# A change to a kernel

A Trainium2 kernel in raw Bass. Each change is traced through the code before it is run; then its result is given, and at the end why.

## The inputs

From the reference program:

~~~python
D_MODEL = 1024
BATCH = 1
SEQ = 256
DEPTH = 1
DEC_BATCH = 8
DEC_SEQ = 4
PAST_LEN = 2048
PAGE_SIZE = 128
N_META = 16
CHUNK = 64
EPS = 1e-6
H_A = 8
DK_A = 128
DV_A = 128
CONV_W = 4
CONV_CH = 2 * H_A * DK_A + H_A * DV_A
H_B = 4
DK_B = 128
DV_B = 256
GATE_RANK = 16
GATE_TAU = 16.0
N_GROUPS = 4
EXPERTS_PER_GROUP = 8
N_EXPERTS = N_GROUPS * EXPERTS_PER_GROUP
TOP_K_FINE = 2
D_FF_E = 256
COL_SIZES = (CONV_CH, H_A * DV_A, H_A, H_A, H_B * DK_B, H_B * DK_B, H_B * DV_B, H_B * DV_B, GATE_RANK, D_MODEL, D_MODEL)
IN_COLS = sum(COL_SIZES)
kernel_name = 'hybrid_gdn_gla_hmoe_step'
F32 = jnp.float32
_drawn_inputs = setup_inputs
def setup_inputs(seed: int = 0) -> dict:
    key = jax.random.key(seed)
    ks = jax.random.split(key, 32)
    def nrm(i, shape, scale):
        return jax.random.normal(ks[i], shape, F32) * scale
    dt = jnp.exp(jax.random.uniform(ks[10], (DEPTH, H_A), F32, minval=float(np.log(1e-3)), maxval=float(np.log(1e-1))))
    return {
        'x_prompt': nrm(0, (BATCH, SEQ, D_MODEL), 1.0),
        'x_sample': nrm(1, (DEC_BATCH, DEC_SEQ, D_MODEL), 1.0),
        'state_delta': nrm(2, (DEPTH, DEC_BATCH, H_A, DK_A, DV_A), 0.1),
        'state_conv': nrm(3, (DEPTH, DEC_BATCH, CONV_W - 1, CONV_CH), 1.0),
        'state_gla': nrm(4, (DEPTH, DEC_BATCH, H_B, DK_B, DV_B), 0.5),
        'meta_tokens': nrm(5, (N_META, D_MODEL), 1.0),
        'norm_mix': 1.0 + nrm(6, (DEPTH, D_MODEL), 0.02),
        'w_in': nrm(7, (DEPTH, D_MODEL, IN_COLS), D_MODEL ** -0.5),
        'conv_w': nrm(8, (DEPTH, CONV_W, CONV_CH), CONV_W ** -0.5),
        'a_log': jnp.log(jax.random.uniform(ks[9], (DEPTH, H_A), F32, minval=1.0, maxval=16.0)),
        'dt_bias': dt + jnp.log(-jnp.expm1(-dt)),
        'norm_a': 1.0 + nrm(11, (DEPTH, DV_A), 0.02),
        'gla_gate_up': nrm(12, (DEPTH, GATE_RANK, H_B * DK_B), GATE_RANK ** -0.5),
        'gla_gate_bias': nrm(13, (DEPTH, H_B * DK_B), 0.1),
        'norm_b': 1.0 + nrm(14, (DEPTH, DV_B), 0.02),
        'w_proj_a': nrm(15, (DEPTH, H_A * DV_A, D_MODEL), (H_A * DV_A) ** -0.5),
        'w_proj_b': nrm(16, (DEPTH, H_B * DV_B, D_MODEL), (H_B * DV_B) ** -0.5),
        'w_out': nrm(17, (DEPTH, D_MODEL, D_MODEL), D_MODEL ** -0.5),
        'norm_ffn': 1.0 + nrm(18, (DEPTH, D_MODEL), 0.02),
        'router_group_w': nrm(19, (DEPTH, D_MODEL, N_GROUPS), D_MODEL ** -0.5),
        'router_group_b': nrm(20, (DEPTH, N_GROUPS), 0.01),
        'router_expert_w': nrm(21, (DEPTH, D_MODEL, N_EXPERTS), D_MODEL ** -0.5),
        'router_expert_b': nrm(22, (DEPTH, N_EXPERTS), 0.01),
        'expert_w_gate': nrm(23, (DEPTH, N_EXPERTS, D_MODEL, D_FF_E), D_MODEL ** -0.5),
        'expert_w_up': nrm(24, (DEPTH, N_EXPERTS, D_MODEL, D_FF_E), D_MODEL ** -0.5),
        'expert_w_down': nrm(25, (DEPTH, N_EXPERTS, D_FF_E, D_MODEL), D_FF_E ** -0.5),
        'norm_final': 1.0 + nrm(26, (D_MODEL,), 0.02),
    }
def setup_inputs(seed=0):
    import zlib
    import numpy as np
    out = dict(_drawn_inputs(seed))
    spreads = {}
    factors = {'norm_a': 14.441,
     'norm_b': 10.637,
     'router_group_b': 8.0,
     'router_expert_b': 12.597,
     'norm_final': 7.806,
     'norm_ffn': 5.454}
    for name, (base, spread) in spreads.items():
        noise = np.random.default_rng([zlib.crc32(name.encode()), seed]).standard_normal(out[name].shape)
        drawn = base * np.exp(spread * noise) if base else spread * noise
        out[name] = jnp.asarray(drawn.astype(out[name].dtype))
    for name, factor in factors.items():
        out[name] = (out[name] * factor).astype(out[name].dtype)
    return out
~~~

## The kernel

This version passes the check below. Parts that the changes do not touch are left out, as marked.

~~~python
from contextlib import ExitStack
import numpy as np
import concourse.bass as bass
from concourse import mybir
F32 = mybir.dt.float32
F32R = mybir.dt.float32r
I32 = mybir.dt.int32
ALU = mybir.AluOpType
ACT = mybir.ActivationFunctionType
AX = mybir.AxisListType
D = 1024
KB = D // 128
# ... lines 13 to 45 left out
def named(nc, stage, names):
    return {n: nc.alloc_semaphore(f"{stage}_{n}") for n in names.split()}
# ... lines 48 to 54 left out
def bc_mid(ap2, n):
    return ap2.unsqueeze(1).to_broadcast([ap2.shape[0], n, ap2.shape[1]])
def bc_last(ap, n):
    k = len(ap.shape)
    return ap.unsqueeze(k).to_broadcast([*ap.shape, n])
# ... lines 60 to 68 left out
class Core:
    def __init__(self, nc, ctx, i_, o_):
        self.nc, self.ctx, self.i_, self.o_ = nc, ctx, i_, o_
        self.addr, self.views = {}, 0
        def sb(name, shape, dt=F32):
            v = ctx.enter_context(nc.sbuf_tensor(name, shape, dt))
            self.addr[name] = nc.sbuf_base - 4 * int(np.prod(shape[1:]))
            return v
        self.ring = sb("ring", [128, SLOTS, SW])
        self.hT = sb("hT", [128, KB, NT])
        self.hH = self.rounded("hT", 0, KB * NT, KB, NT)
        self.hL = sb("hL", [128, KB, NT], F32R)
        self.oaT = sb("oaT", [128, HA, NT])
        m = self.masks = sb("masks", [128, 21, 128])
        self.ident, self.U, self.SL, self.SU, self.BLK = (m[:, k, :] for k in range(5))
        self.PAIR = [m[:, k, :] for k in range(5, 8)]
        self.GR = m[:, 8:13, :]
        places = m[:, 13:17, :].rearrange("p a b -> p (a b)")
        self.places = places
        self.PLACE = [places[:, 112 * x:112 * x + 112] for x in range(2)]
# ... lines 89 to 94 stand in the diff
        self.at = 0
        self.cnti = sb("cnti", [128, 1], I32)
        self.AR = 24960
        self.arena = sb("arena", [128, self.AR])
        P = self.piece
        self.epsc = P(1)
        self.ss, self.rstd = P(3), P(3)
        self.nm, self.nf = P(8), P(8)
        self.cw = P(CW * NCB, CW, NCB)
        self.na, self.nb = P(1), P(2)
        self.sm = P(48, 3, 16)
        self.t1, self.t2 = P(24, 3, 8), P(24, 3, 8)
        self.beta = P(24, 3, 8)
        self.nbeg = P(24, 3, 8)
        self.gg = P(24, 3, 8)
        self.kw = P(24, 3, 8)
        self.egl = P(16, 2, 8)
        self.egl3, self.gm3 = P(72, 9, 8), P(72, 9, 8)
        self.hrow, self.hbc = P(16), P(16)
        self.rbias = P(36)
        self.psum = [ctx.enter_context(nc.psum_tensor(f"ps{k}", [128, 512], F32)) for k in range(8)]
        self.ring_in = [ctx.enter_context(nc.semaphore(f"ring_in{s}")) for s in range(SLOTS)]
        self.exp_in = [ctx.enter_context(nc.semaphore(f"exp_in{s}")) for s in range(ESLOTS)]
        self.exp_late = [ctx.enter_context(nc.semaphore(f"exp_late{s}")) for s in range(4)]
        self.unit_done = ctx.enter_context(nc.semaphore("unit_done"))
        self.w_hi = ctx.enter_context(nc.semaphore("w_hi"))
        self.w_lo = ctx.enter_context(nc.semaphore("w_lo"))
        self.stored = ctx.enter_context(nc.semaphore("stored"))
        self.LOW = self.rounded("ring", 0, SLOTS * SW, SLOTS, SW)
        self.HQ = [self.rounded("ring", SW * p, SW) for p in (2, 3)]
        self.FIRST_Z = self.carve_r(8480, SW)
        self.last_slots = (self.hT.rearrange("p j t -> p (j t)")[:, 0:SW], self.plain("hL", 0, SW))
        self.w_in = i_["w_in"][0].rearrange("(p j) c -> p j c", j=KB)
    @staticmethod
    def shaped(v, dims):
        if len(dims) == 2:
            return v.rearrange("p (a b) -> p a b", b=dims[1])
        if len(dims) == 3:
            return v.rearrange("p (a b c) -> p a b c", b=dims[1], c=dims[2])
        return v
    def piece(self, n, *dims):
        v = self.small[:, self.at:self.at + n]
# ... lines 137 to 142 left out
    def rounded(self, tensor, off, n, *dims):
        self.views += 1
        v = self.nc.alloc_sbuf_tensor_at(f"rounded{self.views}", [128, n], F32R, offset=self.addr[tensor] + 4 * off)
        return self.shaped(v[:, :], dims)
# ... lines 147 to 150 left out
    def carve_r(self, off, n, *dims):
        assert off + n <= self.AR, (off, n)
        return self.rounded("arena", off, n, *dims)
    def slot8(self, n):
        return self.ring[:, n % SLOTS, :].rearrange("p (j c) -> p j c", j=KB)
    def bank4(self, b, l=128):
        return self.psum[b][:, :].rearrange("p (h t) -> p h t", h=4)[:, :, 0:l]
# ... lines 158 to 198 left out
    def low_part(self, eng, on, n, HI, home=None):
# ... lines 200 to 202 left out
        on.tensor_tensor(self.LOW[:, n % SLOTS, :], self.ring[:, n % SLOTS, :], HI[n % 3] if home is None else home, ALU.subtract).then_inc(self.w_lo, 1)
# ... lines 204 to 232 left out
def front(k):
    nc, i_, o_ = k.nc, k.i_, k.o_
    ident, U, SL, SU, BLK, PAIR, GR = k.ident, k.U, k.SL, k.SU, k.BLK, k.PAIR, k.GR
    U3, SL3, SU3, R03, ones, seg, masks = k.U3, k.SL3, k.SU3, k.R03, k.ones, k.seg, k.masks
    hH, hL, oaT, psum, unit_done, w_in, lrT = k.hH, k.hL, k.oaT, k.psum, k.unit_done, k.w_in, k.lrT
    epsc, ss, rstd, nm, nf, cw, na, nb, sm, t1, t2 = k.epsc, k.ss, k.rstd, k.nm, k.nf, k.cw, k.na, k.nb, k.sm, k.t1, k.t2
    beta, nbeg, gg, kw, egl, egl3, gm3, hrow, hbc, rbias = k.beta, k.nbeg, k.gg, k.kw, k.egl, k.egl3, k.gm3, k.hrow, k.hbc, k.rbias
# ... lines 240 to 249 left out
    HI = [k.carve_r(21376, SW), k.carve_r(A1 + 9216, SW), k.carve_r(11480, SW)]
# ... lines 251 to 255 left out
    WSH, WSL = k.carve_r(23728, KB * 48, KB, 48), k.carve_r(24112, KB * 48, KB, 48)
# ... lines 257 to 288 left out
        sp.dma_start(na, i_["norm_a"][0].rearrange("(p a) -> p a", a=1)).then_inc(s["late_in"], 16)
        for a in range(2):
            sp.dma_start(nb[:, a:a + 1], i_["norm_b"][0, 128 * a:128 * a + 128].rearrange("(p a) -> p a", a=1)).then_inc(s["late_in"], 16)
        sp.dma_start(nf, i_["norm_ffn"][0].rearrange("(p j) -> p j", j=KB)).then_inc(s["late_in"], 16)
        sp.dma_start(rbias[:, 0:4], i_["router_group_b"][0].partition_broadcast(128)).then_inc(s["late_in"], 16)
        sp.dma_start(rbias[:, 4:36], i_["router_expert_b"][0].partition_broadcast(128)).then_inc(s["late_in"], 16)
        sp.wait_ge(s["last_evac"], 6)
        sp.dma_start(o_["conv_p"][0, 0], SCO[0:3, :]).then_inc(k.stored, 16)
        sp.dma_start(o_["conv_s"][0].rearrange("b r c -> (b r) c"), SCO[3:27, :]).then_inc(k.stored, 16)
        sp.wait_ge(s["late_in"], 96)
    @block.gpsimd
    def _(pl):
        link = Chain(pl, s["pool_c"])
        def keep(ap, pattern, base, cm):
            link(nc.gpsimd.affine_select(out=ap, in_=ap, compare_op=ALU.is_ge, fill=0.0, base=base,
                                   pattern=pattern, channel_multiplier=cm))
        def blocks(ap, m):
            v = ap.rearrange("p (a b) -> p a b", b=m)
            n = ap.shape[1] // m
            keep(v, [[-m, n], [0, m]], 0, 1)
# ... lines 309 to 314 stand in the diff
        keep(ident, [[-1, 128]], 0, 1)
        pl.drain().then_inc(s["ident_ready"], 1)
        link(nc.gpsimd.memset(ROW[:, :, :], 1.0))
        keep(ROW, [[1, 16], [-1, 16]], 0, 0)
        keep(ROW, [[-1, 16], [1, 16]], 0, 0)
        pl.drain().then_inc(s["row_ready"], 1)
        link(nc.gpsimd.memset(masks[:, 1:, :], 1.0))
        link(nc.gpsimd.memset(seg[:, :], 1.0))
        keep(U, [[1, 128]], 0, -1)
        keep(SL, [[-1, 128]], -1, 1)
        keep(SU, [[1, 128]], -1, -1)
        blocks(BLK, 16)
        for M, m in zip(PAIR, (16, 32, 64)):
            v = M.rearrange("p (a h b) -> p a h b", h=2, b=m)
            n = 128 // (2 * m)
            keep(v, [[-2 * m, n], [-1000, 2], [0, m]], -m, 1)
            keep(v, [[2 * m, n], [0, 2], [0, m]], 2 * m - 1, -1)
        link(nc.gpsimd.tensor_copy(GR[:, 0, :], U))
        for r, m in ((1, 8), (2, 64), (3, 32), (4, 16)):
            v = GR[:, r, :].rearrange("p (a h b) -> p a h b", h=2, b=m)
            for h, src in ((0, SL), (1, U)):
# ... lines 336 to 341 left out
        link(nc.gpsimd.memset(k.places, 0.0))
        for x in range(2):
            for w in range(2):
                v = k.PLACE[x][:, 64 * (1 - w) + TAIL + 16 * x:64 * (1 - w) + TAIL + 16 * x + 16]
                link(nc.gpsimd.memset(v, 1.0))
                v = v.rearrange("p (g t) -> p g t", t=TS)
                keep(v, [[-32, 4], [-1, TS]], -4 * w, 1)
                keep(v, [[32, 4], [1, TS]], 4 * w, -1)
            v = k.ROWS[x].rearrange("p (g u) -> p g u", u=32)[:, :, 0:TS]
            link(nc.gpsimd.memset(v, 1.0))
            keep(v, [[-4, 4], [-1, TS]], -(TAIL + 16 * x), 1)
            keep(v, [[4, 4], [1, TS]], TAIL + 16 * x, -1)
        for M, src in ((U3, U), (SL3, SL), (SU3, SU)):
            link(nc.gpsimd.tensor_copy(M, src))
            keep(M[:, 0:TAIL], [[0, TAIL]], TAIL - 1, -1)
            v = M[:, TAIL:L[2]].rearrange("p (a b) -> p a b", b=TS)
            keep(v, [[-TS, NB], [0, TS]], -TAIL, 1)
            keep(v, [[TS, NB], [0, TS]], TAIL + TS - 1, -1)
        link(nc.gpsimd.tensor_copy(R03[:, 0:TAIL], GR[:, 1, 0:TAIL]))
        link(nc.gpsimd.tensor_copy(R03[:, TAIL:L[2]], U3[:, TAIL:L[2]]))
# ... lines 362 to 367 stand in the diff
            x = XC[:, b % 3, :]
            nc.gpsimd.tensor_copy(LAST[:, b, 0:3], x[:, TP:TP + 3])
            nc.gpsimd.tensor_copy(LAST[:, b, 3:27].rearrange("p (a r) -> p a r", r=3),
                            x[:, XS:].rearrange("p (a r) -> p a r", r=TS + 3)[:, :, TS:]).then_inc(s["last_ready"], 1)
            if b == 19:
                pl.wait_ge(unit_done, 20)
                nc.gpsimd.memset(RS[:, :], 0.0)
                link(nc.gpsimd.memset(SPREAD[:, :, :], 1.0))
                keep(SPREAD, [[-1, 16], [0, 128]], 0, 1)
                keep(SPREAD, [[1, 16], [0, 128]], 0, -1)
                pl.drain().then_inc(s["spread_ready"], 1)
    @block.scalar
    def _(act):
        link = Chain(act, s["act_c"])
        act.preload_act_table_set(LN_EXP)
        act.wait_ge(s["ident_ready"], 1)
        for c in range(3):
            l = L[c]
            act.wait_ge(s[f"x{c}_in"], (32, 16, 32)[c])
# ... lines 387 to 398 left out
        for r in range(3):
            nc.scalar.activation(XC[:, r, 0:3], ones[:, 0:3], ACT.Copy, scale=0.0)
# ... lines 401 to 408 left out
        def small():
# ... lines 410 to 452 left out
        for b in range(NCB):
# ... lines 454 to 470 left out
            if b == 1:
                small()
# ... lines 473 to 495 left out
    def _(dve):
        link = Chain(dve, s["dve_c"])
# ... lines 498 to 502 left out
        for j in range(KB):
            dve.wait_ge(s["hH_ready"], j + 1)
            nc.vector.scalar_tensor_tensor(hL[:, j, :], psum[TB[j % 4]][:, 0:NT], nm[:, j:j + 1], hH[:, j, :],
                                           ALU.mult, ALU.subtract).then_inc(s["xT_evac"], 1)
        k.low_part(dve, nc.vector, 0, HI)
        dve.wait_ge(s["wsh_ready"], 1)
        nc.vector.tensor_tensor(WSL, wsm, WSH, ALU.subtract).then_inc(s["ws_ready"], 1)
        k.low_part(dve, nc.vector, 1, HI)
        dve.wait_ge(s["par_ready"], 1)
        def gates_in():
            dve.wait_ge(s["small_ready"], 3)
            for c in range(3):
# ... lines 515 to 517 left out
                link(nc.vector.scalar_tensor_tensor(t1[0:l, c, :], t2[0:l, c, :], 2.0, sm[0:l, c, 8:16], ALU.mult, ALU.subtract))
            dve.drain().then_inc(s["g_ready"], 1)
        def gates_out():
            dve.wait_ge(s["g_ready"], 4)
            for c in range(3):
                l = L[c]
                link(nc.vector.tensor_tensor(t2[0:l, c, :], t2[0:l, c, :], t1[0:l, c, :], ALU.add))
                link(nc.vector.scalar_tensor_tensor(gg[0:l, c, :], t2[0:l, c, :], -1.0, hbc[0:l, 0:8], ALU.mult, ALU.mult))
# ... lines 526 to 528 left out
            link(nc.vector.tensor_tensor(gm3[0:48, :, :], bc_mid(gg[0:48, 2, :], 9), bc_last(seg[0:48, :], 8), ALU.mult))
# ... lines 530 to 569 left out
    def _(pe):
        mm = nc.tensor.matmul
# ... lines 572 to 588 left out
        def parameters():
# ... lines 590 to 592 left out
            mm(psum[6][:, 96:112], ones[0:1, :], hrow[0:1, :], start=True, stop=True).then_inc(s["par_done"], 1)
# ... lines 594 to 600 left out
        def small():
# ... lines 602 to 604 left out
        def decays():
# ... lines 606 to 608 left out
            for c in range(3):
                l = L[c]
                p = psum[7][:, 32 * c:32 * c + 32]
                mm(p[0:l, 0:8], (U if c < 2 else U3)[0:l, 0:l], gg[0:l, c, :], start=True, stop=True)
                ins = mm(p[0:l, 8:16], (SL if c < 2 else SL3)[0:l, 0:l], gg[0:l, c, :], start=True, stop=True)
                if c < 2:
                    ins = mm(p[:, 16:24], ones[:, :], gg[:, c, :], start=True, stop=True)
                else:
                    ins = mm(psum[7][:, 96:168], ones[0:l, :], gm3[0:l, :, :].rearrange("p a b -> p (a b)"), start=True, stop=True)
# ... lines 618 to 639 left out
        for b in range(NCB):
# ... lines 641 to 648 left out
            if b == 1:
                small()
# ... lines 651 to 680 left out
            spread(i)
            if i in (6, 8, 10):
                turn_last(i // 2)
            if i == 4:
                pe.wait_ge(s["vT_evac"], 8)
            if 4 <= i < 12:
                turn_k(i - 4)
    ctx.close()
    nc.clear_and_free_semaphores(list(s.values()))
    nc.all_engine_barrier()
def delta(k):
    core = k
    nc, i_, o_ = k.nc, k.i_, k.o_
    ident, U, SL, SU, BLK, PAIR = k.ident, k.U, k.SL, k.SU, k.BLK, k.PAIR
    U3, SL3, SU3, ones, PLACE, ROWS = k.U3, k.SL3, k.SU3, k.ones, k.PLACE, k.ROWS
    psum, unit_done, oaT, bank4, beta, nbeg, gg, egl, egl3 = k.psum, k.unit_done, k.oaT, k.bank4, k.beta, k.nbeg, k.gg, k.egl, k.egl3
    KT = k.carve(0, HA * NT, HA, NT)
    Kd = k.carve(2432, 3072, 3, 8, 128)
    V = k.carve(5504, 3072, 3, 8, 128)
# ... lines 700 to 705 stand in the diff
    QK = k.carve(0, 8 * NT, 8, NT)
    blocks_before = units(N_QB)
    QB_BANK = (6, 5, 4, 7)
    def both(hh):
        return buf[hh][bEG][:, :, 64:128].rearrange("p h (b w t) -> p h b w t", w=2, t=TS)
    SA = k.carve(A1 + 11264, 4096, 4, 8, 128)
    free = k.ring.rearrange("p s c -> p (s c)")
    SB = k.shaped(free[:, 0:4096], (4, 8, 128))
# ... lines 714 to 720 stand in the diff
        sa_in kr0_in kr1_in qk_ready dve_c""")
    ctx = ExitStack()
    block = ctx.enter_context(nc.Block())
    @block.sync
    def _(sp):
        for h in range(8):
            if h == 0:
                sp.wait_ge(k.stored, STORED_FRONT)
            sp.dma_start(sample_state(h), i_["state_delta"][0, :, h].rearrange("b k v -> k b v")).then_inc(s["sa_in"], 16)
        for hh in range(2):
            sp.wait_ge(s["p9_done"], 5 + hh)
            for x in range(2):
                for g in range(4):
                    at = TAIL + TS * (4 * x + g)
                    sp.dma_start(KR[hh][x][32 * g:32 * g + TS, :, :], Kd[at:at + TS, 2, 4 * hh:4 * hh + 4, :]).then_inc(s[f"kr{hh}_in"], 16)
        for h in range(8):
            sp.wait_ge(s["su_ready"], 4 * (h // 2) + 4)
            sp.dma_start(o_["sd_s"][0, :, h].rearrange("b k v -> k b v"), sample_state(h)).then_inc(k.stored, 16)
        sp.wait_ge(s["s_ready"], 6)
        sp.dma_start(o_["sd_p"][0, 0].rearrange("h k v -> k h v"), S[:, :, :]).then_inc(k.stored, 16)
    @block.gpsimd
# ... lines 742 to 748 stand in the diff
                hs = slice(4 * hh, 4 * hh + 4)
                if c:
                    pl.wait_ge(s["s_ready"], i - 1)
                elif hh:
# ... lines 753 to 760 stand in the diff
            for hh in range(2):
                i = 2 * c + hh
                w = buf[hh]
                hs = slice(4 * hh, 4 * hh + 4)
                tk = slice(T0[c], T0[c] + l)
                pl.wait_ge(s["b_ready"], i + 1)
                nc.gpsimd.tensor_tensor(w[bB0][0:l, :, 0:l], w[bB][0:l, :, 0:l], bc_mid(BLK[0:l, 0:l], 4),
                                  ALU.mult).then_inc(s["b0_ready"], 1)
                pl.wait_ge(s["b0_ready"], i + 1)
                nc.gpsimd.tensor_tensor(w[bY][0:l, :, 0:l], bc_mid(ident[0:l, 0:l], 4), w[bB0][0:l, :, 0:l],
                                  ALU.subtract).then_inc(s["y1_ready"], 1)
                pl.wait_ge(s["at1_ready"], i + 1)
                nc.gpsimd.tensor_tensor(w[bAT][0:l, :, 0:l], w[bAT][0:l, :, 0:l], bc_mid(mU[0:l, 0:l], 4),
                                  ALU.mult).then_inc(s["at_ready"], 1)
                pl.wait_ge(s["eg_ready"], i + 1)
                if c == 2:
                    e, q = (v.rearrange("p h (b t) -> p h b t", t=TS) for v in (w[bEG][:, :, TAIL:l], oaT[:, hs, TP:NT]))
                    nc.gpsimd.tensor_tensor(both(hh)[:, :, :, 0, :], e, q, ALU.mult)
                p = slice(0, l if c < 2 else TAIL)
                nc.gpsimd.tensor_tensor(w[bEG][:, :, p], w[bEG][:, :, p], oaT[:, hs, tk][:, :, p], ALU.mult).then_inc(s["qe_ready"], 1)
            if c < 2:
                for r, M in enumerate(PAIR):
                    for hh in range(2):
                        w = buf[hh]
                        pl.wait_ge(s["d_ready"], 2 * c + hh + 1)
                        if r:
                            pl.wait_ge(s["lz_done"], 6 * c + 2 * (r - 1) + hh + 1)
                        nc.gpsimd.tensor_tensor(w[bE][:, :, :], w[bD][:, :, :], bc_mid(M, 4), ALU.mult).then_inc(s["e_ready"], 1)
                    if r == 0:
                        core.low_part(pl, nc.gpsimd, N_QB + c, core.HQ, core.HQ[c])
            else:
                core.low_part(pl, nc.gpsimd, N_QB + 2, core.HQ, core.HQ[0])
    @block.scalar
# ... lines 794 to 799 stand in the diff
                    act.wait_ge(s["s_ready"], i - 1)
                    nc.scalar.activation(w[bAT][32:64, :, 0:l], bc_mid(ident[32:64, 0:l], 4), ACT.Copy, scale=0.0)
                    nc.scalar.activation(w[bAT][64:64 + l, :, 0:l], bc_mid(ident[64:64 + l, 64:64 + l], 4), ACT.Copy)
                act.wait_ge(s["diff_done"], i + 1)
                nc.scalar.activation(w[bDT][0:l, :, 0:l], bank4(b0, l)[0:l], ACT.Exp).then_inc(s["dt_ready"], 1)
                act.wait_ge(s["eg_done"], i + 1)
                nc.scalar.activation(w[bEG][:, :, 0:l], bank4(b0 + 3, l), ACT.Exp).then_inc(s["eg_ready"], 1)
            for hh in range(2):
                i, w, b0 = 2 * c + hh, buf[hh], 4 * hh
                act.wait_ge(s["d0_ready"], i + 1)
                nc.scalar.activation(w[bD][0:l, :, 0:l], bank4(b0, l)[0:l], ACT.Copy).then_inc(s["d_ready"], 1)
            for hh in range(2):
                i, w, b0 = 2 * c + hh, buf[hh], 4 * hh
                act.wait_ge(s["sq2_done"], i + 1)
                nc.scalar.activation(w[bD2][0:l, :, 0:l], bank4(b0 + 1, l)[0:l], ACT.Copy).then_inc(s["d2_ready"], 1)
            if c < 2:
                core.high_part(act, N_QB + c, core.HQ, core.HQ[c])
            for hh in range(2):
                i, w, b0 = 2 * c + hh, buf[hh], 4 * hh
                act.wait_ge(s["p4_done"], i + 1)
                nc.scalar.activation(w[bD0][0:l, :, 0:l], bank4(b0, l)[0:l], ACT.Copy).then_inc(s["d4_ready"], 1)
                nc.scalar.activation(w[bB0][0:l, :, 0:l], bank4(b0 + 1, l)[0:l], ACT.Copy).then_inc(s["b4_ready"], 1)
            for hh in range(2):
                i, w, b0 = 2 * c + hh, buf[hh], 4 * hh
                act.wait_ge(s["p8_done"], i + 1)
                nc.scalar.activation(w[bD2][0:l, :, 0:l], bank4(b0 + 3, l)[0:l], ACT.Copy).then_inc(s["d8_ready"], 1)
            if c < 2:
                for k in range(3):
                    for hh in range(2):
                        w, b0 = buf[hh], 4 * hh
                        act.wait_ge(s["lz_done"], 6 * c + 2 * k + hh + 1)
                        nc.scalar.activation(w[bD0], bank4(b0 + 2, l), ACT.Copy).then_inc(s["x_ready"], 1)
            else:
# ... lines 833 to 843 left out
                for hh in range(2):
                    decay(hh)
                    act.wait_ge(s["r_ready"], 3 + hh)
                    nc.scalar.activation(buf[hh][bDT][64:64 + l, :, :], bank4(4 * hh)[64:64 + l], ACT.Copy).then_inc(s["qs_ready"], 1)
                next_part(0)
                for hh in range(2):
                    act.wait_ge(s["row0_done"], hh + 1)
                    nc.scalar.activation(VR[hh][0], bank4(4 * hh + 3), ACT.Copy).then_inc(s["row0_ready"], 1)
                decay(2)
                decay(3)
                act.wait_ge(s["o_done"], 5)
                nc.scalar.activation(oaT[:, :, 256:NT], psum[6][:, 0:384].rearrange("p (h t) -> p h t", h=8), ACT.Copy).then_inc(s["oT_ready"], 1)
                for b in range(1, 4):
                    next_part(b)
                    if b == 1:
                        core.high_part(act, N_QB + 2, core.HQ, core.HQ[0])
            if c < 2:
                for hh in range(2):
                    i, b0 = 2 * c + hh, 4 * hh
                    act.wait_ge(s["o_done"], i + 1)
                    nc.scalar.activation(oaT[:, 4 * hh:4 * hh + 4, T0[c]:T0[c] + l], bank4(b0 + 2, l), ACT.Copy).then_inc(s["oT_ready"], 1)
    @block.vector
    def _(dve):
# ... lines 867 to 872 stand in the diff
                    return w[x][0:l, :, 0:l]
                dve.wait_ge(s["kk_done"], i + 1)
                dve.wait_ge(s["dt_ready"], i + 1)
                link(nc.vector.tensor_tensor(m(bB), bank4(b0 + 1, l)[0:l], m(bDT), ALU.mult))
                dve.wait_ge(s["sb_ready"], i + 1)
                nc.vector.tensor_tensor(m(bB), m(bB), m(bE), ALU.mult).then_inc(s["b_ready"], 1)
                nc.vector.tensor_tensor(m(bAT), bank4(b0 + 2, l)[0:l], m(bDT), ALU.mult).then_inc(s["at1_ready"], 1)
            for hh in range(2):
                i, w, b0 = 2 * c + hh, buf[hh], 4 * hh
                dve.wait_ge(s["dT_done"], i + 1)
                nc.vector.tensor_tensor(w[bD0][0:l, :, 0:l], bank4(b0, l)[0:l], bc_mid(BLK[0:l, 0:l], 4), ALU.mult).then_inc(s["d0_ready"], 1)
            for hh in range(2):
                i, w, b0 = 2 * c + hh, buf[hh], 4 * hh
                dve.wait_ge(s["sq2_done"], i + 1)
                nc.vector.tensor_copy(w[bB2][0:l, :, 0:l], bank4(b0 + 2, l)[0:l]).then_inc(s["b2_ready"], 1)
            for done, ready, bk in ((s["p4_done"], s["y2_ready"], 3), (s["p8_done"], s["y3_ready"], 2), (s["p9_done"], s["y4_ready"], 0)):
                for hh in range(2):
                    i, w, b0 = 2 * c + hh, buf[hh], 4 * hh
                    dve.wait_ge(done, i + 1)
                    nc.vector.tensor_tensor(w[bY][0:l, :, 0:l], w[bY][0:l, :, 0:l], bank4(b0 + bk, l)[0:l], ALU.add).then_inc(ready, 1)
            if c < 2:
                for k in range(3):
                    for hh in range(2):
                        w, b0 = buf[hh], 4 * hh
                        n = 6 * c + 2 * k + hh + 1
                        dve.wait_ge(s["lz_done"], n)
                        nc.vector.tensor_copy(w[bB2], bank4(b0 + 1, l)).then_inc(s["z_ready"], 1)
                    for hh in range(2):
                        w, b0 = buf[hh], 4 * hh
                        n = 6 * c + 2 * k + hh + 1
                        dve.wait_ge(s["lw_done"], n)
                        nc.vector.tensor_tensor(w[bY], w[bY], bank4(b0 + 3, l), ALU.subtract).then_inc(s["y_ready"], 1)
            def residual(hh):
                w, hs = buf[hh], slice(4 * hh, 4 * hh + 4)
                dve.wait_ge(s["ks_done"], 2 * (c - 1) + hh + 1)
                r = w[bE][0:l, :, :]
                link(nc.vector.tensor_tensor(r, bank4(4 * hh, 128)[0:l], bc_last(nbeg[0:l, c, hs], 128), ALU.mult))
                nc.vector.tensor_tensor(r, r, V[0:l, c, hs, :], ALU.add).then_inc(s["r_ready"], 1)
            def new_values(hh):
                w, hs = buf[hh], slice(4 * hh, 4 * hh + 4)
                dve.wait_ge(s["vn_done"], 2 * c + hh + 1)
                nc.vector.tensor_tensor(w[bDT][0:l, :, :], bank4(4 * hh + 1, 128)[0:l], bc_last(beta[0:l, c, hs], 128), ALU.mult).then_inc(s["vn_ready"], 1)
            def prompt_state(hh):
                hs = slice(4 * hh, 4 * hh + 4)
                dve.wait_ge(s["ds_done"], 2 * c + hh + 1)
                d = bank4(4 * hh + 3 if c < 2 else 5 + 2 * hh, 128)
                if c == 0:
                    nc.vector.tensor_copy(S[:, hs, :], d).then_inc(s["s_ready"], 1)
                else:
                    e = egl[:, 1, hs] if c == 1 else egl3[:, 0, hs]
                    link(nc.vector.tensor_tensor(S[:, hs, :], S[:, hs, :], bc_last(e, 128), ALU.mult))
                    nc.vector.tensor_tensor(S[:, hs, :], S[:, hs, :], d, ALU.add).then_inc(s["s_ready"], 1)
# ... lines 925 to 959 left out
    def _(pe):
        mm = nc.tensor.matmul
        def tr(out, in_, n):
            return nc.tensor.transpose(out, in_, ident[0:n, 0:n])
        for c in range(3):
            l = L[c]
            tk = slice(T0[c], T0[c] + l)
            mU = U if c < 2 else U3
            def four(b, lhs, rhs, hh, start=True):
                for h in range(4):
                    ins = mm(bank4(b, l)[0:l, h, :], lhs[0:l, h, 0:l], rhs[0:l, h, 0:l], start=True, stop=True)
                return ins
            for hh in range(2):
                i, w, b0 = 2 * c + hh, buf[hh], 4 * hh
                if c:
                    pe.wait_ge(s["s_ready"], i - 1)
                    pe.wait_ge(s["oT_ready"], i - 1)
                for h in range(4):
                    ins = mm(bank4(b0 + 1, l)[0:l, h, :], KT[:, 4 * hh + h, tk], KT[:, 4 * hh + h, tk], start=True, stop=True)
# ... lines 979 to 991 stand in the diff
                for h in range(4):
                    ins = tr(bank4(b0, l)[0:l, h, :], w[bB][0:l, h, 0:l], l)
                ins.then_inc(s["dT_done"], 1)
            for hh in range(2):
                i, w, b0 = 2 * c + hh, buf[hh], 4 * hh
                pe.wait_ge(s["d0_ready"], i + 1)
                pe.wait_ge(s["b0_ready"], i + 1)
                pe.wait_ge(s["at1_ready"], i + 1)
                four(b0 + 1, w[bB0], w[bD0], hh)
                four(b0 + 2, w[bD0], w[bB0], hh).then_inc(s["sq2_done"], 1)
            for hh in range(2):
                i, w, b0 = 2 * c + hh, buf[hh], 4 * hh
                pe.wait_ge(s["d2_ready"], i + 1)
                pe.wait_ge(s["b2_ready"], i + 1)
                pe.wait_ge(s["y1_ready"], i + 1)
                pe.wait_ge(s["eg_ready"], i + 1)
                pe.wait_ge(s["d_ready"], i + 1)
                four(b0 + 3, w[bD2], w[bY], hh)
                four(b0, w[bB2], w[bD2], hh)
                four(b0 + 1, w[bD2], w[bB2], hh).then_inc(s["p4_done"], 1)
            for hh in range(2):
                i, w, b0 = 2 * c + hh, buf[hh], 4 * hh
# ... lines 1014 to 1018 left out
            for hh in range(2):
                i, w, b0 = 2 * c + hh, buf[hh], 4 * hh
                pe.wait_ge(s["d8_ready"], i + 1)
                pe.wait_ge(s["y3_ready"], i + 1)
                four(b0, w[bD2], w[bY], hh).then_inc(s["p9_done"], 1)
            if c < 2:
                for k in range(3):
                    for hh in range(2):
                        w, b0 = buf[hh], 4 * hh
# ... lines 1028 to 1037 left out
                    for hh in range(2):
                        w, b0 = buf[hh], 4 * hh
# ... lines 1040 to 1042 left out
                        four(b0 + 3, w[bD0], w[bB2], hh).then_inc(s["lw_done"], 1)
            def values(hh):
                i, w, b0 = 2 * c + hh, buf[hh], 4 * hh
# ... lines 1046 to 1051 left out
            if c < 2:
                for hh in range(2):
                    i, w, b0 = 2 * c + hh, buf[hh], 4 * hh
# ... lines 1055 to 1061 left out
                    pe.wait_ge(s["at_ready"], i + 1)
                    pe.wait_ge(s["qe_ready"], i + 1)
# ... lines 1064 to 1072 left out
            else:
                def old_states(hh):
                    pe.wait_ge(s["y4_ready"], 5 + hh)
                    pe.wait_ge(s["qe_ready"], 5 + hh)
                    pe.wait_ge(s["kc_ready"], 1 + hh)
                    for h in range(4):
                        for x in range(2):
                            for g in range(4):
                                ins = mm(bank4(4 * hh + 2 + x)[32 * g:32 * g + 8, h, :], buf[hh][bEG][:, h, 64 + 8 * (4 * x + g):72 + 8 * (4 * x + g)],
                                         sample_state(4 * hh + h)[:, 4 * x + g, :], start=True, stop=True)
                    ins.then_inc(s["old_done"], 1)
                def old_values(hh):
# ... lines 1085 to 1087 left out
                    for h in range(4):
                        st = S[:, 4 * hh + h, :]
                        mm(bank4(4 * hh)[0:TAIL, h, :], KT[:, 4 * hh + h, 256:TP], st, start=False, stop=False)
                        mm(bank4(4 * hh)[64:64 + TAIL, h, :], buf[hh][bEG][:, h, 0:TAIL], st, start=False, stop=False)
                    pe.wait_ge(s["old1_ready"], hh + 1)
                    mm(o, PLACE[1], OLD[hh][1], start=False, stop=True).then_inc(s["ks_done"], 1)
                def rows(hh):
                    pe.wait_ge(s["vn_ready"], 5 + hh)
                    mm(psum[4 * hh + 3][:, :], ROWS[0], buf[hh][bDT][0:l, :, :], start=True, stop=True).then_inc(s["row0_done"], 1)
                    pe.wait_ge(s["qs_ready"], hh + 1)
                    mm(psum[4 * hh][:, :], ROWS[1], buf[hh][bDT][0:l, :, :], start=True, stop=True).then_inc(s["row1_done"], 1)
# ... lines 1099 to 1108 left out
                def next_block(b):
                    core.block_of_slot(pe, N_QB + b // 2, b % 2, QB_BANK[b], [core.HQ[b // 2]] * 3)
# ... lines 1111 to 1124 left out
                pe.wait_ge(s["at_ready"], 6)
                pe.wait_ge(s["qk_ready"], 1)
                o = psum[6][:, 0:384].rearrange("p (h t) -> p h t", h=8)
                for h in range(8):
                    hh, q = divmod(h, 4)
                    ins = mm(o[:, h, :], buf[hh][bDT][0:112, q, :], buf[hh][bAT][0:112, q, 0:l], start=True, stop=True)
                ins.then_inc(s["o_done"], 1)
                pe.wait_ge(s["row0_ready"], 2)
                for hh in range(2):
                    for h in range(4):
                        ins = mm(bank4(5 + 2 * hh)[:, h, :], Kd[0:TAIL, 2, 4 * hh + h, :], buf[hh][bDT][0:TAIL, h, :], start=True, stop=True)
# ... lines 1136 to 1149 left out
def gla(k):
    nc, i_, o_ = k.nc, k.i_, k.o_
    ident, U, SL, SL3, U3, R03, GR = k.ident, k.U, k.SL, k.SL3, k.U3, k.R03, k.GR
    PLACE, hH, hL, psum, bank4, unit_done, lrT, oaT = k.PLACE, k.hH, k.hL, k.psum, k.bank4, k.unit_done, k.lrT, k.oaT
# ... lines 1154 to 1168 left out
    s = named(nc, "gla", """up_in qk_ready v_ready lg_done soft_ready lg_ready kb_done kd_done kdec_ready kd_ready
        ex_done ex_ready q_ready pair_done at_ready o_done oT_ready ds_done s_ready
# ... lines 1171 to 1173 left out
    HI = [k.carve_r(8576 + SW * p, SW) for p in range(3)]
# ... lines 1175 to 1212 left out
    def _(pl):
# ... lines 1214 to 1223 left out
        nc.gpsimd.tensor_copy(AT2[64:64 + l3, :, :], bc_mid(ident[64:64 + l3, 64:64 + l3], HB)).then_inc(s["pad_ready"], 1)
# ... lines 1225 to 1232 left out
        link = Chain(act, s["act_c"])
# ... lines 1234 to 1307 left out
    def _(dve):
        link = Chain(dve, s["dve_c"])
# ... lines 1310 to 1312 left out
        for c in range(3):
            l = L[c]
            dve.wait_ge(s["soft_ready"], c + 1)
            nc.vector.scalar_tensor_tensor(LG[0:l, c, :], psum[4 + c][0:l, :], 0.0, TL[c % 2][0:l, :], ALU.min, ALU.subtract).then_inc(s["lg_ready"], 1)
# ... lines 1317 to 1334 left out
        def queries(i):
# ... lines 1336 to 1343 left out
            nc.vector.tensor_tensor(KP[p][:, :, :], bc_mid(kk, 4), EX[i % 3][:, 2:6, :], ALU.mult)
            nc.vector.tensor_tensor(QP[i % 4][:, :, :], bc_mid(q, 5), EX[i % 3][:, 0:5, :], ALU.mult).then_inc(s["q_ready"], 1)
        def pairs(i):
# ... lines 1347 to 1350 left out
            nc.vector.tensor_tensor(AT[p][:, :], bank4(4 * p + 2)[:, 0, :], U, ALU.mult).then_inc(s["at_ready"], 1)
# ... lines 1352 to 1368 left out
        nc.vector.tensor_tensor(AT2[0:l3, :, :], psum[2][0:l3, 0:192].rearrange("p (h t) -> p h t", h=HB), bc_mid(U3[0:l3, 0:l3], HB), ALU.mult).then_inc(s["at2_ready"], 1)
# ... lines 1370 to 1385 left out
    def _(pe):
        mm = nc.tensor.matmul
# ... lines 1388 to 1394 left out
        for u in range(12):
# ... lines 1396 to 1409 left out
            if 2 <= u < 10:
# ... lines 1411 to 1414 left out
                mm(psum[7][:, 0:NT], k.ones[:, :], SQ[h % 2], start=True, stop=True).then_inc(s["sum_done"], 1)
        pe.wait_ge(s["lg_ready"], 3)
        for c in range(3):
# ... lines 1418 to 1425 left out
            mm(psum[4 + c % 2][0:l, :], (SL if c < 2 else SL3)[0:l, 0:l], LG[0:l, c, :], start=True, stop=True).then_inc(s["kd_done"], 1)
# ... lines 1427 to 1432 left out
        def exps2():
            a = psum[5][:, 128:512].rearrange("p (h r t) -> p h r t", h=HB, r=2)
            for h in range(HB):
                for r, m in enumerate((U3, R03)):
# ... lines 1437 to 1455 left out
        for i in range(SC2):
# ... lines 1457 to 1468 left out
            pe.wait_ge(s["at_ready"], i + 1)
# ... lines 1470 to 1539 left out
class RouteTiles:
    def __init__(self, k):
        mk = k.plain("masks", 8 * 128, 1664)
# ... lines 1543 to 1555 left out
def merge(k):
    nc, i_, o_ = k.nc, k.i_, k.o_
    oaT, ones, psum, unit_done, epsc, nb = k.oaT, k.ones, k.psum, k.unit_done, k.epsc, k.nb
# ... lines 1559 to 1562 left out
    LASTH = k.carve_r(EXT + 2 * SW, SW)
# ... lines 1564 to 1570 left out
    HI = [k.carve_r(at, SW) for at in (4384, 4384 + SW, 21984)]
    OAH = [k.carve_r(at, NT) for at in (*(X_AT + 3072 + NT * j for j in range(4)), 24032, 24032 + NT, 24032 + 2 * NT, 2432)]
    OAL = k.rounded("oaT", 0, HA * NT, HA, NT)
    OBH, MGH = k.hH, k.hL
    OBL, MGL = k.carve_r(0, 8 * NT, 8, NT), k.carve_r(MG_AT, 8 * NT, 8, NT)
# ... lines 1576 to 1610 left out
    def _(pl):
        link = Chain(pl, s["pool_c"])
# ... lines 1613 to 1617 left out
        for j in range(8):
            pl.wait_ge(s["oah_ready"], j + 1)
            nc.gpsimd.tensor_tensor(OAL[:, j, :], oaT[:, j, :], OAH[j], ALU.subtract).then_inc(s["oal_ready"], 1)
# ... lines 1621 to 1624 left out
        nc.gpsimd.tensor_tensor(WR, WR, bc_last(nfj, 36), ALU.mult).then_inc(s["wr_ready"], 1)
# ... lines 1626 to 1628 left out
        link(nc.gpsimd.iota(T.IOI, [[1, CAP]], base=0, channel_multiplier=0))
# ... lines 1630 to 1638 left out
        link = Chain(act, s["act_c"])
# ... lines 1640 to 1690 left out
    def _(dve):
# ... lines 1692 to 1708 left out
        for b in range(8):
# ... lines 1710 to 1713 left out
            nc.vector.tensor_tensor(ob(OBL, b), ob(obT, b), OBH[:, b, :], ALU.subtract).then_inc(s["obl_ready"], 1)
        def merged_low(b):
            dve.wait_ge(s["mgh_ready"], b + 1)
            nc.vector.tensor_tensor(MGL[:, b, :], MG[:, b, :], MGH[:, b, :], ALU.subtract).then_inc(s["mgl_ready"], 1)
# ... lines 1718 to 1755 left out
    def _(pe):
        mm = nc.tensor.matmul
        def square_sum(h):
            pe.wait_ge(s["sq_ready"], h + 1)
            for e in range(2):
                ins = mm(psum[SB[h]][:, 0:NT], ones[:, :], SQ[h % 2][:, e, :], start=(e == 0), stop=(e == 1))
# ... lines 1762 to 1833 left out
def experts(k):
    nc, i_, o_ = k.nc, k.i_, k.o_
    ident, SU, ones, psum, epsc, nf = k.ident, k.SU, k.ones, k.psum, k.epsc, k.nf
# ... lines 1837 to 1840 left out
    H = [k.plain("masks", 4 * 128 + 256 * p, 256) for p in range(2)]
    HT = [k.plain("masks", 128, 256, 2, 128), k.plain("small", 24, 256, 2, 128)]
# ... lines 1843 to 1854 left out
    s = named(nc, "experts", """d4_ready ex4_ready d2_ready w2_ready oh_ready
        rank_done comb_ready cnt_ready p_ready xg_done xg_ready ptx_done cmb_ready pt_ready
# ... lines 1857 to 1938 left out
        link = Chain(act, s["act_c"])
# ... lines 1940 to 2009 left out
    def _(dve):
        V = nc.vector
        link = Chain(dve, s["dve_c"])
        def first_of_max(v, n, out_max, eq, ky, oh, top):
            link(V.tensor_reduce(out_max, v, AX.X, ALU.max))
            link(V.tensor_tensor(eq, v, bc_last(out_max, n), ALU.is_equal))
            link(V.tensor_tensor(ky, eq, bc_mid(DESC[:, 8 - n:8], 3), ALU.mult))
            link(V.tensor_reduce(top, ky, AX.X, ALU.max))
            link(V.tensor_tensor(oh, ky, bc_last(top, n), ALU.is_equal))
        lg = LT[:, :, 0:4]
        first_of_max(lg, 4, gmax, eq4, ky4, oh4, gkey)
        V.tensor_tensor(ex4, lg, bc_last(gmax, 4), ALU.subtract).then_inc(s["d4_ready"], 1)
        link(V.tensor_tensor(TE4, LT[:, :, 4:36].rearrange("p c (g e) -> p c g e", g=4), bc_last(oh4, 8), ALU.mult))
# ... lines 2023 to 2026 left out
        V.tensor_tensor(w2, a2, a1, ALU.subtract).then_inc(s["d2_ready"], 1)
        link(V.tensor_tensor(eq8, oh1, oh2, ALU.add))
        for c in range(3):
            link(V.tensor_tensor(A[:, c, :].rearrange("p (g e) -> p g e", g=4), bc_mid(eq8[:, c, :], 4), bc_last(oh4[:, c, :], 8), ALU.mult))
# ... lines 2031 to 2036 left out
        def combine():
# ... lines 2038 to 2045 left out
            link(V.tensor_tensor(wt8, oh1, bc_last(w1, 8), ALU.mult))
            link(V.tensor_tensor(oh2, oh2, bc_last(w2, 8), ALU.mult))
            link(V.tensor_tensor(wt8, wt8, oh2, ALU.add))
            for c in range(3):
                l = L[c]
                ins = V.tensor_tensor(comb[0:l, c, :].rearrange("p (g e) -> p g e", g=4), bc_mid(wt8[0:l, c, :], 4), bc_last(oh4[0:l, c, :], 8), ALU.mult)
# ... lines 2052 to 2055 left out
        def places(v, i):
            if i >= 2:
                dve.wait_ge(s["ptx_done"], v * QUADS + i - 1)
            for c in range(3):
                ins = V.tensor_tensor(P[i % 2][:, c, :].rearrange("t (e p) -> t e p", e=4), bc_mid(IO, 4),
                                      bc_last(key[:, c, 4 * i:4 * i + 4], CAP), ALU.is_equal)
            ins.then_inc(s["p_ready"], 1)
        def tokens(v, i, u):
# ... lines 2064 to 2066 left out
            V.tensor_tensor(XG[i % 2][:, 4 * u:4 * u + 4, :], psum[3 - u][:, :].rearrange("p (j t) -> p j t", j=4),
                            bc_last(nf[:, 4 * u:4 * u + 4], 128), ALU.mult).then_inc(s["xg_ready"], 1)
# ... lines 2069 to 2147 left out
    def _(pe):
        mm, tr = nc.tensor.matmul, nc.tensor.transpose
# ... lines 2150 to 2154 left out
        for c in range(3):
            l = L[c]
            ins = mm(psum[4 + c][0:l, 0:32], SU[0:l, 0:l], A[0:l, c, :], start=True, stop=(c == 0))
            for b in range(c):
                ins = mm(psum[4 + c][0:l, 0:32], ones[:, 0:l], A[:, b, :], start=False, stop=(b == c - 1))
            ins.then_inc(s["rank_done"], 1)
        for c in range(3):
            ins = mm(psum[7][:, 0:32], ones[0:L[c], :], A[0:L[c], c, :], start=(c == 0), stop=(c == 2))
# ... lines 2163 to 2174 left out
        def turn_places(v, i):
            pe.wait_ge(s["xg_ready"], v * 2 * QUADS + 2 * i + 1)
# ... lines 2177 to 2224 left out
        def spread_norm(n):
            pe.wait_ge(s["wn_in"], 16 * n)
            for half in range(2):
                ins = mm(WN[half][:, :], ones[0:1, :], WNR[:, 512 * half:512 * half + 512], start=True, stop=True)
            ins.then_inc(s["wn_ready"], 1)
        def one_pass(v):
            gather(v, 0, 0)
            gather(v, 0, 1)
            pe.wait_ge(s["xg_ready"], v * 2 * QUADS + 1)
# ... lines 2234 to 2237 left out
            for i in range(QUADS):
                free = psum[(i + 1) % 2][:, 0:128]
                pe.wait_ge(s["xg_ready"], v * 2 * QUADS + 2 * i + 2)
# ... lines 2241 to 2271 left out
def build(nc, i_, o_):
    with ExitStack() as ctx:
        k = Core(nc, ctx, i_, o_)
        front(k)
        delta(k)
# ... lines 2277 to 2292 left out
    arrays, ins, outs = {}, {}, {}
# ... lines 2294 to 2296 left out
        ins[name] = nc.dram_tensor(f"in_{name}", a.shape, _mybir.dt.from_np(a.dtype), kind="ExternalInput").ap()
# ... lines 2298 to 2302 left out
~~~

## The check

Each version is built for the chip and then run in the instruction-level simulator with its race detector on. The run must end, and the outputs must be finite and agree with the reference within bounds. A version can fail by a data race, a semaphore race, a deadlock, NaN or inf, wrong values, a read of memory that it has not written, or a refusal by the build. The simulator fills memory that was never written with NaN and refuses most reads of bytes that still belong to an earlier tile.

## Change 1, to the kernel above

~~~diff
--- before.py
+++ after.py
@@ -89,6 +89,8 @@
         self.ROWS = [places[0:48, 224 + 128 * x:352 + 128 * x] for x in range(2)]
         self.U3, self.SL3, self.SU3, self.R03 = (m[:, k, :] for k in range(17, 21))
         self.ones = sb("ones", [128, 128])
+        self.ones_r = self.rounded("ones", 0, 128)
+        self.SL_r, self.SL3_r = self.rounded("masks", 2 * 128, 128), self.rounded("masks", 18 * 128, 128)
         self.seg = sb("seg", [128, 9])
         self.lrT = sb("lrT", [64, NT])[32:64, :]
         self.small = sb("small", [128, 1300])
@@ -309,6 +311,7 @@
             keep(v, [[m, n], [0, m]], m - 1, -1)
         link(nc.gpsimd.memset(epsc, EPS))
         link(nc.gpsimd.memset(ones[:, :], 1.0))
+        link(nc.gpsimd.tensor_copy(k.ones_r, ones[:, :]))
         link(nc.gpsimd.memset(lrT, 1.0))
         link(nc.gpsimd.memset(ident, 1.0))
         keep(ident, [[1, 128]], 0, -1)
@@ -362,6 +365,8 @@
         keep(seg[:, 0:1], [[0, 1]], TAIL - 1, -1)
         keep(seg[:, 1:9], [[-TS, NB]], -TAIL, 1)
         keep(seg[:, 1:9], [[TS, NB]], TAIL + TS - 1, -1)
+        link(nc.gpsimd.tensor_copy(k.SL_r, SL))
+        link(nc.gpsimd.tensor_copy(k.SL3_r, SL3))
         pl.drain().then_inc(s["mask_ready"], 1)
         for b in range(NCB):
             pl.wait_ge(s["hist_ready"], b + 1)
@@ -700,6 +705,7 @@
     MB = [A1 + 5632 * hh for hh in range(2)]
     buf = [[k.carve(MB[hh] + 512 * x, 512, 4, 128) for x in range(11)] for hh in range(2)]
     (bDT, bB, bD0, bB0, bD2, bB2, bD, bE, bY, bAT, bEG) = range(11)
+    UGL, UGH = ([k.carve_r(MB[hh] + 512 * x, 512, 4, 128) for hh in range(2)] for x in (bD2, bB2))
     KR = [[buf[hh][bD0], buf[hh][bB0]] for hh in range(2)]
     VR = [[buf[hh][bD2], buf[hh][bD]] for hh in range(2)]
     OLD = [[buf[hh][bB], buf[hh][bB2]] for hh in range(2)]
@@ -714,7 +720,7 @@
     def sample_state(h):
         return (SA if h < 4 else SB)[:, h % 4, :, :]
     S = k.carve(A1 + 15360, 1024, 8, 128)
-    s = named(nc, "delta", """xg_ready sb_ready diff_done kk_done eg_done dt_ready eg_ready b_ready at1_ready at_ready qe_ready
+    s = named(nc, "delta", """xg_ready ugh_ready ugl_ready sb_ready diff_done kk_done eg_done dt_ready eg_ready b_ready at1_ready at_ready qe_ready
         dT_done d0_ready d_ready b0_ready y1_ready e_ready sq2_done d2_ready b2_ready p4_done y2_ready d4_ready
         b4_ready p8_done y3_ready d8_ready p9_done y4_ready lz_done z_ready x_ready lw_done y_ready ks_done
         kc_ready old_done old0_ready old1_ready qs_ready decayed r_ready vn_done vn_ready o_done oT_ready ds_done s_ready row0_done row0_ready row1_done row1_ready su_done su_ready
@@ -742,7 +748,7 @@
     def _(pl):
         for c in range(3):
             l = L[c]
-            mU, mSL, mSU = (U, SL, SU) if c < 2 else (U3, SL3, SU3)
+            mU, mSU = (U, SU) if c < 2 else (U3, SU3)
             for hh in range(2):
                 i = 2 * c + hh
                 w = buf[hh]
@@ -753,8 +759,7 @@
                     pl.wait_ge(k.stored, STORED_FRONT)
                 if c == 2:
                     nc.gpsimd.tensor_copy(both(hh)[:, :, :, 1, :], KT[:, hs, TP:NT].rearrange("p h (b t) -> p h b t", t=TS)).then_inc(s["kc_ready"], 1)
-                nc.gpsimd.tensor_tensor(w[bD2][0:l, :, 0:l], bc_mid(mSL[0:l, 0:l], 4), bc_last(gg[0:l, c, hs], l), ALU.mult)
-                nc.gpsimd.tensor_tensor(w[bB2][0:l, :, :], bc_mid(ones[0:l, :], 4), bc_last(gg[0:l, c, hs], 128),
+                nc.gpsimd.tensor_tensor(w[bD2][0:l, :, 0:l], bc_mid(mU[0:l, 0:l], 4), bc_last(gg[0:l, c, hs], l),
                                   ALU.mult).then_inc(s["xg_ready"], 1)
                 nc.gpsimd.tensor_tensor(w[bE][0:l, :, 0:l], bc_mid(mSU[0:l, 0:l], 4), bc_last(beta[0:l, c, hs], l),
                                   ALU.mult).then_inc(s["sb_ready"], 1)
@@ -794,6 +799,10 @@
     def _(act):
         for c in range(3):
             l = L[c]
+            for hh in range(2):
+                i = 2 * c + hh
+                act.wait_ge(s["xg_ready"], i + 1)
+                nc.scalar.activation(UGH[hh][0:l, :, 0:l], buf[hh][bD2][0:l, :, 0:l], ACT.Copy).then_inc(s["ugh_ready"], 1)
             for hh in range(2):
                 i, w, b0 = 2 * c + hh, buf[hh], 4 * hh
                 if c == 2:
@@ -867,6 +876,10 @@
         link = Chain(dve, s["dve_c"])
         for c in range(3):
             l = L[c]
+            for hh in range(2):
+                i = 2 * c + hh
+                dve.wait_ge(s["ugh_ready"], i + 1)
+                nc.vector.tensor_tensor(UGL[hh][0:l, :, 0:l], buf[hh][bD2][0:l, :, 0:l], UGH[hh][0:l, :, 0:l], ALU.subtract).then_inc(s["ugl_ready"], 1)
             for hh in range(2):
                 i, w, b0 = 2 * c + hh, buf[hh], 4 * hh
                 def m(x):
@@ -979,13 +992,12 @@
                 for h in range(4):
                     ins = mm(bank4(b0 + 2, l)[0:l, h, :], KT[:, 4 * hh + h, tk], oaT[:, 4 * hh + h, tk], start=True, stop=True)
                 ins.then_inc(s["kk_done"], 1)
-                pe.wait_ge(s["xg_ready"], i + 1)
-                for h in range(4):
-                    ins = mm(bank4(b0, l)[0:l, h, :], w[bD2][0:l, h, 0:l], mU[0:l, 0:l], start=True, stop=True)
-                ins.then_inc(s["diff_done"], 1)
-                for h in range(4):
-                    ins = mm(bank4(b0 + 3, l)[:, h, :], w[bB2][0:l, h, :], mU[0:l, 0:l], start=True, stop=True)
-                ins.then_inc(s["eg_done"], 1)
+                pe.wait_ge(s["ugl_ready"], i + 1)
+                later = (core.SL_r if c < 2 else core.SL3_r)[0:l, 0:l]
+                mm(bank4(b0, l)[0:l], later, UGH[hh][0:l, :, 0:l], start=True, stop=False)
+                mm(bank4(b0, l)[0:l], later, UGL[hh][0:l, :, 0:l], start=False, stop=True).then_inc(s["diff_done"], 1)
+                mm(bank4(b0 + 3, l), core.ones_r[0:l, :], UGH[hh][0:l, :, 0:l], start=True, stop=False)
+                mm(bank4(b0 + 3, l), core.ones_r[0:l, :], UGL[hh][0:l, :, 0:l], start=False, stop=True).then_inc(s["eg_done"], 1)
             for hh in range(2):
                 i, w, b0 = 2 * c + hh, buf[hh], 4 * hh
                 pe.wait_ge(s["b_ready"], i + 1)
~~~

### Trace

1. The hunks in diff order:
- `Core.__init__`: new F32R views `ones_r` (bytes of `ones`), `SL_r` (`masks` word 256, plane 2) and `SL3_r` (word 2304, plane 18).
- `front`, Pool: `tensor_copy` of `ones` into `ones_r`.
- `front`, Pool: `tensor_copy` of SL and SL3 into their views, before the `mask_ready` drain.
- `delta`: `UGL` is an F32R view of bD2, `UGH` of bB2, for both halves.
- `delta`: semaphores `ugh_ready` and `ugl_ready`.
- Pool: `mSL` goes. bD2 now holds U·g, and the bB2 product is removed.
- ACT: a new loop copies bD2 into UGH.
- DVE: a new loop writes UGL = bD2 − UGH.
- PE: eight small fp32 matmuls per half become four wide F32R ones on banks b0 and b0+3.

2. Are the view addresses right? `self.rounded` needs `self.addr["ones"]`, which `sb` sets in the line before. `masks` was allocated earlier. The unpacking `m[:, k, :] for k in range(5)` gives ident 0, U 1, SL 2, SU 3, and `range(17, 21)` gives U3 17, SL3 18. The offsets 2*128 and 18*128 match. `hH` is already built by `rounded` between two `sb` calls, so views there do not disturb later addresses.

3. Who writes the F32R constants? The ones copy follows `memset(ones)` inside `link`, on the same bytes and in the same order, so each element is read and written at one address. The values 0 and 1 survive any rounding. The `Chain` body is left out, but every Pool step that depends on an earlier one already goes through it, such as `memset(ident)` then `keep(ident...)`. The `ident_ready` drain comes after the ones copy, and the `mask_ready` drain after the SL copies. Could a later write spoil plane 2 or 18? `memset(masks[:, 1:, :])` comes earlier, `k.places` covers planes 13 to 16, and the `keep` on SL3 is inside the loop before. `nc.all_engine_barrier()` ends `front`, so `delta` reads finished constants.

4. Does the generator unpack properly? `UGL, UGH = ([...] for x in (bD2, bB2))` yields two lists: UGL on x=4, UGH on x=5. bD2 and bB2 are bound in the line above. `k` is the argument of `delta`; the loops `for k in range(3)` rebind only inside the engine functions, and the new PE code uses `core`. Offsets `MB[hh] + 512 * x` equal those of `buf`.

5. Is the algebra kept? Before, bank b0 held out[m,n] = Σ SL[t,m]·g[t]·U[t,n], with the gated SL stationary. Now SL is stationary and U[t,n]·g[t] moves, which is the same sum. Bank b0+3 was Σ g[t]·U[t,n] on all 128 rows; `ones_r[0:l,:]` against the same moving operand gives that. UGH plus UGL recovers the fp32 product to the low part's rounding, and the stationary values are exact. For c=2 both `mU` = U3 and `SL3_r` are used, as before.

6. Are shapes and PSUM legal? For c=0, l=128: output [128,4,128], moving 512 columns, one bank. For c=2, l=48: output [48,4,48] at stride 128, moving 192 columns, and [128,4,48] for the second. The Trainium skill's PSUM page states that a first matmul clears the bits of the whole bank on its quadrants, and a later one without that flag adds where bits are set. The start=True matmul writes all four heads at once, and the start=False one names the same columns, so it adds everywhere. No other group is open in b0 or b0+3 in between: the two pairs are in separate banks.

7. Do the F32R operands have F32R writers? UGH is written by ACT, UGL by `nc.vector.tensor_tensor`, and the constants by Pool. Existing `low_part` calls write `LOW` in F32R on both DVE and Pool. The in-place form has a printed precedent: `OAL` is `rounded("oaT")` and receives `oaT - OAH`. An F32R contraction of 48 rows has no printed precedent, and the Trainium skill does not say that it is barred; this remains a small uncertainty.

8. Run c=0. Pool writes bD2 of half 0, `xg_ready` 1. For half 1 it waits `k.stored`, then `xg_ready` 2. ACT waits 1, writes UGH[0], `ugh_ready` 1; waits 2, writes UGH[1], `ugh_ready` 2. ACT's UGH[1] write therefore also follows the store wait that formerly protected bB2. DVE waits `ugh_ready` 1 and 2, and raises `ugl_ready` 1 and 2. PE waits `ugl_ready` 1, which also covers UGH through DVE's wait. ACT has read bD2 before DVE overwrites it.

9. Are the buffers safe when reused inside c? ACT rewrites bD2 and DVE rewrites bB2 after `sq2_done`. PE issues that matmul after the wide ones, and the skill's TensorE page says matmuls start and complete in program order. The reads are over.

10. Middle trip, c=1, i=2 and 3. ACT now writes bB2 without its own `s_ready` wait. Does the wait travel? Pool waits `s_ready` ≥ 1 (then 2) before bD2 and `xg_ready` 3 (then 4). `s_ready` rises after `ds_done`, by which time PE has finished the `lw_done` matmuls that read bB2. The chain PE, DVE, Pool, ACT orders the write. The F32 reads of bD2 as `four(b0, w[bD2], ...)` ended earlier still.

11. Last trip, c=2, i=4 and 5: is there a cycle? ACT blocks on `xg_ready` 6, hence on `s_ready` 4, from DVE's c=1 tail. ACT's own c=1 duty, `oT_ready` 3 and 4, precedes the new loop. The printed c=1 tail of DVE (`residual`, `new_values`, `prompt_state`) waits on PE only; lines 925 to 959 are left out. Pool's c=2 opening waits only on `s_ready`. PE's c=2 waits `s_ready` 3 and 4, `oT_ready` 3 and 4, then `ugl_ready` 5 and 6, all reached. OLD and VR reuse bB2 and bD2 only after the inverse has consumed them.

12. Were any waits removed? PE's `xg_ready` wait is replaced by `ugl_ready`, which implies it. ACT still waits `diff_done` and `eg_done` before its Exp reads, and the increments ride on the last matmul of each pair. `sb_ready` still follows the bE write. Each new semaphore has a single incrementing engine, so no wait can be met by a foreign increment. No printed line still uses `mSL`.

13. Weighing: every suspicion about order closes. The riskiest new access is ACT's write of UGH over bB2 in c=1 and c=2, closed by Pool's `pl.wait_ge(s["s_ready"], i - 1)` before `xg_ready`. The remaining doubt is a builder rule on F32R shapes. The forecast is that the version should pass.

Verdict before the run: it passes the check (chance of passing: 88 in 100).

### Result

The version read memory that it had not written, or went out of bounds.

~~~text
RuntimeError: Attempt to read data for sbuf tensor ones (id: 12) accessed memory that's potentially conflicting with
  - rounded2_50 (line 147, 
~~~

## Trying a fix

The message, cut after "line 147,", refuses a read through `ones` because its bytes belong to `rounded2_50`. `hH` takes view number 1, so view 2 is `ones_r`. Change 1 copies into `k.ones_r` in `front`; afterwards `parameters()`, `decays()` and `XC` setup still read those bytes as `ones`. A write through a view that comes from `alloc_sbuf_tensor_at`, as here, hands its bytes to that view. The copies into `SL_r` and `SL3_r` repeat the slip: `decays()` and `gla` read plain `SL` and `SL3`. The repair must keep plain ownership except while `delta` uses the views. Extra storage is risky: `delta` fills the arena to 24960, likely, and `SLOTS` is not shown. So the copies move to the start of `delta`, and Pool writes all three back by their plain names after `eg_done` reaches 6.

~~~diff
--- before.py
+++ after.py
@@ -312,5 +312,4 @@
         link(nc.gpsimd.memset(epsc, EPS))
         link(nc.gpsimd.memset(ones[:, :], 1.0))
-        link(nc.gpsimd.tensor_copy(k.ones_r, ones[:, :]))
         link(nc.gpsimd.memset(lrT, 1.0))
         link(nc.gpsimd.memset(ident, 1.0))
@@ -366,6 +365,4 @@
         keep(seg[:, 1:9], [[-TS, NB]], -TAIL, 1)
         keep(seg[:, 1:9], [[TS, NB]], TAIL + TS - 1, -1)
-        link(nc.gpsimd.tensor_copy(k.SL_r, SL))
-        link(nc.gpsimd.tensor_copy(k.SL3_r, SL3))
         pl.drain().then_inc(s["mask_ready"], 1)
         for b in range(NCB):
@@ -747,4 +744,7 @@
     @block.gpsimd
     def _(pl):
+        nc.gpsimd.tensor_copy(core.ones_r, ones[:, :])
+        nc.gpsimd.tensor_copy(core.SL_r, core.masks[:, 2, :])
+        nc.gpsimd.tensor_copy(core.SL3_r, SL3)
         for c in range(3):
             l = L[c]
@@ -796,4 +796,9 @@
             else:
                 core.low_part(pl, nc.gpsimd, N_QB + 2, core.HQ, core.HQ[0])
+                pl.wait_ge(s["eg_done"], 6)
+                nc.gpsimd.tensor_copy(ones[:, :], core.ones_r)
+                nc.gpsimd.tensor_copy(core.masks[:, 2, :], core.SL_r)
+                nc.gpsimd.tensor_copy(SL3, core.SL3_r)
+                pl.drain()
     @block.scalar
     def _(act):
~~~

The barrier closing `front` puts the copies after its plain reads; `xg_ready`, `ugh_ready` and `ugl_ready` carry them to PE. `eg_done` 6 follows PE's last read of all three views, so the write-back races with nothing printed, and later stages find plain owners again. No space or semaphore is added. Remaining risks are a left-out line of `delta` that reads `ones`, `SL` or `SL3`, a missing barrier at its end, and a second fault in the wide matmuls. These are judged modest. Chance of passing: 80 in 100.

The patched version passed the check.

The pass confirms that `front` may keep the plain names once the copies sit in `delta`; it was not run on a chip. The patched program rewrites identical values and the aliases remain, so only the check is quieted. Six in-place copies are spent, and the views hold only inside `delta`. Pool's earlier `eg_ready` wait already implies `eg_done` 6. The patch assumes that left-out `delta` lines read no plain name meanwhile. Separate storage for the views is the other place to mend.

## Why change 1 failed

The deciding rule is the check's refusal of bytes that hold another tile's data, which it applies to aliased names too. Before the change no second name was laid over `ones` or `masks` in the printed `Core` and `front`, so plain reads found plain owners.

Only the checker objects: the copy rewrites 1.0 as 1.0 in place, so a later read on a chip would still find 1.0 (not run).

The trace in hindsight. Step 3 went wrong. It asked "Who writes the F32R constants?" and settled that by order and value ("The values 0 and 1 survive any rounding"). It never asked who still reads those bytes under the old name.

Printed `front` code shows it: `ones[0:1, :]` and the decays matmul `mm(p[:, 16:24], ones[:, :], ...)` read `ones` after the copy. The same decays code reads `SL` and `SL3` after their copies, so the `masks` views were due the same refusal (not run alone). The patched version makes those copies only in `delta` and writes the plain names again before `gla`.

Step 7 took `OAL` as precedent for writing in place. There, the printed read `oaT[:, j, :]` is the operand of the very instruction that takes the bytes over, which does not show that a later read is allowed. UGL over bD2 is the sound case: ACT rewrites bD2 under its own name before PE reads it. The doubt about F32R shapes in step 13 did not materialise, since the patched version keeps those matmuls.

To carry over. When a change lays a second-dtype view over a live tensor and writes through it, list every later read under the old name. In this simulator most such reads are refused when the view comes from `alloc_sbuf_tensor_at`, as here, unless the old name is written again first, even when the values are identical.
